# Row-sum kernel: rows regrouped into three DRAM blocks, with a separate buffer for the leading row and a new schedule of early stores

A Trainium2 kernel in Tile, reviewed for correctness before it was run.

## The reference

~~~python
import numpy as np
def setup_inputs():
    batch, seq, dim = 32, 512, 1024
    return {
        "x": np.random.randn(batch, seq, dim).astype(np.float32),
    }
def reference(x: np.ndarray) -> np.ndarray:
    return np.sum(x, axis=-1).astype(np.float32)
import numpy as _np_drawn
_drawn = setup_inputs
def setup_inputs():
    _np_drawn.random.seed(54002051)
    return _drawn()
~~~

## The kernel before

This version passed the check below.

~~~python
import concourse.bass as bass
import concourse.tile as tile
from concourse import bass_utils, mybir
F32 = mybir.dt.float32
ADD = mybir.AluOpType.add
COPY = mybir.ActivationFunctionType.Copy
X = mybir.AxisListType.X
BODY = 80
Z = 48
G = 16
BUFS = 3
ACT_ROWS = 7
CUT = 544
CUTS = (0, 9, 13, 15)
EARLY = 2
def row_sums(nc, x: bass.AP, out: bass.AP):
    P = nc.NUM_PARTITIONS
    x_flat = x.flatten_outer_dims()
    R, D = x_flat.shape
    C = R // P
    assert R % P == 0 and C == BODY + Z and BODY % G == 0 and Z % G == 0
    out_flat = out.rearrange("a (b c) -> (a b c)", c=1)
    def block(r0, n):
        x_b = x_flat[r0 : r0 + P * n].rearrange("(p c) d -> p (c d)", p=P)
        out_b = out_flat[r0 : r0 + P * n].rearrange("(p c) -> p c", p=P)
        return x_b, out_b
    x_a, out_a = block(0, BODY)
    x_z, out_z = block(P * BODY, Z)
    def sbuf(name, n):
        return nc.alloc_sbuf_tensor(name, [P, n], F32)
    xt = [sbuf(f"xt{i}", G * D) for i in range(BUFS)]
    tail = sbuf("tail", D + 16)
    pairs = [sbuf(f"pairs{i}", D // 2) for i in range(3)]
    res_a = sbuf("res_a", BODY)
    res_z = sbuf("res_z", Z)
    z0 = Z - G
    names = [f"slot{i}" for i in range(BUFS)] + ["first", "piece0", "piece1", "piece2", "tail0"]
    names += ["tail1", "vec", "act", "early_store", "store"]
    sems = {n: nc.alloc_semaphore(n) for n in names}
    slots = [sems[f"slot{i}"] for i in range(BUFS)]
    vec, act = sems["vec"], sems["act"]
    numbers = [s.num for s in sems.values()]
    assert numbers == list(range(numbers[0], numbers[0] + len(numbers)))
    count = {"vec": 0, "act": 0}
    def rows_dve(t, j, n, res, c):
        nc.vector.tensor_reduce(
            out=res[:, c : c + n],
            in_=t[:, j * D : (j + n) * D].rearrange("p (j d) -> p j d", d=D),
            axis=X,
            op=ADD,
        ).then_inc(vec, 1)
        count["vec"] += 1
    def rows_act(t, j, n, res, c):
        for i in range(n):
            v = t[:, (j + i) * D : (j + i + 1) * D]
            nc.scalar.activation(
                out=v, in_=v, func=COPY, accum_out=res[:, c + i : c + i + 1]
            ).then_inc(act, 1)
            count["act"] += 1
    def pairs_dve(t, a, b, acc, pairs):
        h = (a + b) // 2
        nc.vector.tensor_tensor_reduce(
            out=pairs[:, 0 : h - a], in0=t[:, a:h], in1=t[:, h:b], scale=1.0, scalar=0.0,
            op0=ADD, op1=ADD, accum_out=acc,
        ).then_inc(vec, 1)
        count["vec"] += 1
    n_bufs = (C - G) // G
    freed = {}
    loads = []
    for b in range(n_bufs):
        x_b, c = (x_a, b * G) if b * G < BODY else (x_z, b * G - BODY)
        parts = [(0, G, slots[b % BUFS])] if b else [(0, 1, sems["first"]), (1, G, slots[0])]
        for i, j, s in parts:
            loads.append((b, xt[b % BUFS][:, i * D : j * D], x_b[:, (c + i) * D : (c + j) * D], s))
    last = xt[n_bufs % BUFS]
    for k, (i, j) in enumerate(zip(CUTS, CUTS[1:])):
        loads.append((n_bufs, last[:, i * D : j * D], x_z[:, (z0 + i) * D : (z0 + j) * D], sems[f"piece{k}"]))
    for k, (i, j, gap) in enumerate(((0, CUT, 0), (CUT, D, 16))):
        e = (Z - 1) * D
        loads.append((0, tail[:, i + gap : j + gap], x_z[:, e + i : e + j], sems[f"tail{k}"]))
    nc.vector.memset(tail[:, CUT + 15 : CUT + 16], 0.0).then_inc(vec, 1)
    count["vec"] += 1
    nc.vector.wait_ge(sems["first"], 16)
    for b in range(n_bufs):
        a = ACT_ROWS if b == n_bufs - 1 else 0
        nc.vector.wait_ge(slots[b % BUFS], 16 * (b // BUFS + 1))
        res, c = (res_a, b * G) if b * G < BODY else (res_z, b * G - BODY)
        rows_dve(xt[b % BUFS], 0, G - a, res, c)
        freed[b] = count["vec"]
        if a:
            nc.scalar.wait_ge(slots[b % BUFS], 16 * (b // BUFS + 1))
            rows_act(xt[b % BUFS], G - a, a, res, c + G - a)
    body_vec, body_act = count["vec"], count["act"]
    for k in range(2):
        i, j = CUTS[k], CUTS[k + 1]
        h = (j - i) // 2
        nc.vector.wait_ge(sems[f"piece{k}"], 16)
        rows_dve(last, i, h, res_z, z0 + i)
        nc.scalar.wait_ge(sems[f"piece{k}"], 16)
        rows_act(last, i + h, j - i - h, res_z, z0 + i + h)
    nc.scalar.wait_ge(sems["piece2"], 16)
    rows_act(last, 14, 1, res_z, z0 + 14)
    nc.vector.wait_ge(sems["piece2"], 16)
    pairs_dve(last, 13 * D, 14 * D, res_z[:, z0 + 13 : z0 + 14], pairs[2])
    nc.vector.wait_ge(sems["tail0"], 16)
    pairs_dve(tail, 0, CUT, tail[:, CUT + 14 : CUT + 15], pairs[0])
    nc.vector.wait_ge(sems["tail1"], 16)
    nc.vector.wait_ge(vec, count["vec"])
    pairs_dve(tail, CUT + 14, D + 16, res_z[:, Z - 1 : Z], pairs[1])
    for b, dst, src, s in loads:
        if b >= BUFS:
            nc.sync.wait_ge(vec, freed[b - BUFS])
        nc.sync.dma_start(out=dst, in_=src).then_inc(s, 16)
    nc.sync.wait_ge(sems["tail0"], 16)
    nc.sync.wait_ge(vec, body_vec)
    nc.sync.wait_ge(act, body_act)
    nc.sync.dma_start(out=out_a, in_=res_a[:, :]).then_inc(sems["early_store"], 16)
    nc.sync.dma_start(out=out_z[:, 0:z0], in_=res_z[:, 0:z0]).then_inc(sems["early_store"], 16)
    nc.sync.wait_ge(vec, count["vec"])
    nc.sync.wait_ge(act, count["act"])
    nc.sync.dma_start(out=out_z[:, z0:Z], in_=res_z[:, z0:Z]).then_inc(sems["store"], 16)
    nc.sync.wait_ge(sems["early_store"], 32)
    nc.sync.sem_clear(range(numbers[0], sems["store"].num))
    nc.sync.wait_ge(sems["store"], 16).then_inc(sems["store"], -16)
def kernel_body(tc: tile.TileContext, x: bass.AP, out: bass.AP):
    tc.close()
    tc.compile()
    nc = tc.nc
    row_sums(nc, x, out)
    sp = mybir.EngineType.SP
    fn = nc.m.functions[0]
    entry, body = None, None
    for blk in fn.blocks:
        ops = [i for i in blk.instructions if i.engine == sp]
        if entry is None:
            entry = blk
        elif any(i.opcode == "DMACopy" for i in ops):
            body = blk
            break
    code = list(body.instructions)
    loads = [i for i in code if i.engine == sp and i.opcode == "DMACopy"][:EARLY]
    for load in loads:
        assert not load.sync_info.on_wait
        code.remove(load)
    body.instructions = code
    code = list(entry.instructions)
    at = next(k for k, i in enumerate(code) if i.engine == sp and i.opcode == "Drain")
    code[at:at] = loads
    entry.instructions = code
_INS = ['x']
_OUTS = [((32, 512), 'float32')]
def kernel(**inputs):
    import numpy as _np
    import concourse.bacc as _bacc
    import concourse.tile as _tile
    from concourse import mybir as _mybir
    from concourse.bass_utils import run_bass_kernel_spmd as _run
    nc = _bacc.Bacc("TRN2", target_bir_lowering=False, num_devices=1)
    arrays, args = {}, []
    for name in _INS:
        a = _np.ascontiguousarray(inputs[name])
        if a.dtype.kind in "iu":
            a = a.astype(_np.int64)
        arrays[f"in_{name}_dram"] = a
        args.append(nc.dram_tensor(f"in_{name}_dram", a.shape, _mybir.dt.from_np(a.dtype), kind="ExternalInput").ap())
    for i, (shape, dtype) in enumerate(_OUTS):
        dt = _mybir.dt.from_np(_np.dtype(dtype))
        args.append(nc.dram_tensor(f"out_{i}_dram", shape, dt, kind="ExternalOutput").ap())
    with _tile.TileContext(nc) as tc:
        kernel_body(tc, *args)
    r = _run(nc, [arrays], core_ids=[0])
    got = tuple(r.results[0][f"out_{i}_dram"] for i in range(len(_OUTS)))
    return got[0]
~~~

## The change

The rows are split into blocks of 65, 15 and 48 rows per partition. The first row per partition gets its own small buffer `lead` and its own reduction, so VectorE can start as soon as that short load lands and every later load is one transfer of up to 16 rows. A `groups` list of (block, column, rows) drives the loads and reductions through the same three rotating buffers. The finished sums of all three blocks are stored early, gated on the last piece load instead of the first tail load, so that only the final 16 columns remain for the end.

~~~diff
--- before.py
+++ after.py
@@ -4,10 +4,9 @@
 F32 = mybir.dt.float32
 ADD = mybir.AluOpType.add
 COPY = mybir.ActivationFunctionType.Copy
 X = mybir.AxisListType.X
-BODY = 80
-Z = 48
+BLOCKS = (65, 15, 48)
 G = 16
 BUFS = 3
 ACT_ROWS = 7
 CUT = 544
@@ -17,23 +16,25 @@
     P = nc.NUM_PARTITIONS
     x_flat = x.flatten_outer_dims()
     R, D = x_flat.shape
     C = R // P
-    assert R % P == 0 and C == BODY + Z and BODY % G == 0 and Z % G == 0
+    assert R % P == 0 and C == sum(BLOCKS)
     out_flat = out.rearrange("a (b c) -> (a b c)", c=1)
-    def block(r0, n):
-        x_b = x_flat[r0 : r0 + P * n].rearrange("(p c) d -> p (c d)", p=P)
-        out_b = out_flat[r0 : r0 + P * n].rearrange("(p c) -> p c", p=P)
-        return x_b, out_b
-    x_a, out_a = block(0, BODY)
-    x_z, out_z = block(P * BODY, Z)
+    xs, outs = [], []
+    r0 = 0
+    for n in BLOCKS:
+        xs.append(x_flat[r0 : r0 + P * n].rearrange("(p c) d -> p (c d)", p=P))
+        outs.append(out_flat[r0 : r0 + P * n].rearrange("(p c) -> p c", p=P))
+        r0 += P * n
     def sbuf(name, n):
         return nc.alloc_sbuf_tensor(name, [P, n], F32)
     xt = [sbuf(f"xt{i}", G * D) for i in range(BUFS)]
+    lead = sbuf("lead", D)
     tail = sbuf("tail", D + 16)
     pairs = [sbuf(f"pairs{i}", D // 2) for i in range(3)]
-    res_a = sbuf("res_a", BODY)
-    res_z = sbuf("res_z", Z)
+    sums = [sbuf(f"res{i}", n) for i, n in enumerate(BLOCKS)]
+    x_z, res_z = xs[-1], sums[-1]
+    Z = BLOCKS[-1]
     z0 = Z - G
     names = [f"slot{i}" for i in range(BUFS)] + ["first", "piece0", "piece1", "piece2", "tail0"]
     names += ["tail1", "vec", "act", "early_store", "store"]
     sems = {n: nc.alloc_semaphore(n) for n in names}
@@ -63,16 +64,21 @@
             out=pairs[:, 0 : h - a], in0=t[:, a:h], in1=t[:, h:b], scale=1.0, scalar=0.0,
             op0=ADD, op1=ADD, accum_out=acc,
         ).then_inc(vec, 1)
         count["vec"] += 1
-    n_bufs = (C - G) // G
+    groups = []
+    for k, n in enumerate(BLOCKS):
+        c = 1 if k == 0 else 0
+        end = n - G if k == len(BLOCKS) - 1 else n
+        while c < end:
+            m = min(G, end - c)
+            groups.append((k, c, m))
+            c += m
+    n_bufs = len(groups)
     freed = {}
-    loads = []
-    for b in range(n_bufs):
-        x_b, c = (x_a, b * G) if b * G < BODY else (x_z, b * G - BODY)
-        parts = [(0, G, slots[b % BUFS])] if b else [(0, 1, sems["first"]), (1, G, slots[0])]
-        for i, j, s in parts:
-            loads.append((b, xt[b % BUFS][:, i * D : j * D], x_b[:, (c + i) * D : (c + j) * D], s))
+    loads = [(0, lead[:, :], xs[0][:, 0:D], sems["first"])]
+    for b, (k, c, m) in enumerate(groups):
+        loads.append((b, xt[b % BUFS][:, 0 : m * D], xs[k][:, c * D : (c + m) * D], slots[b % BUFS]))
     last = xt[n_bufs % BUFS]
     for k, (i, j) in enumerate(zip(CUTS, CUTS[1:])):
         loads.append((n_bufs, last[:, i * D : j * D], x_z[:, (z0 + i) * D : (z0 + j) * D], sems[f"piece{k}"]))
     for k, (i, j, gap) in enumerate(((0, CUT, 0), (CUT, D, 16))):
@@ -80,17 +86,17 @@
         loads.append((0, tail[:, i + gap : j + gap], x_z[:, e + i : e + j], sems[f"tail{k}"]))
     nc.vector.memset(tail[:, CUT + 15 : CUT + 16], 0.0).then_inc(vec, 1)
     count["vec"] += 1
     nc.vector.wait_ge(sems["first"], 16)
-    for b in range(n_bufs):
+    rows_dve(lead, 0, 1, sums[0], 0)
+    for b, (k, c, m) in enumerate(groups):
         a = ACT_ROWS if b == n_bufs - 1 else 0
         nc.vector.wait_ge(slots[b % BUFS], 16 * (b // BUFS + 1))
-        res, c = (res_a, b * G) if b * G < BODY else (res_z, b * G - BODY)
-        rows_dve(xt[b % BUFS], 0, G - a, res, c)
+        rows_dve(xt[b % BUFS], 0, m - a, sums[k], c)
         freed[b] = count["vec"]
         if a:
             nc.scalar.wait_ge(slots[b % BUFS], 16 * (b // BUFS + 1))
-            rows_act(xt[b % BUFS], G - a, a, res, c + G - a)
+            rows_act(xt[b % BUFS], m - a, a, sums[k], c + m - a)
     body_vec, body_act = count["vec"], count["act"]
     for k in range(2):
         i, j = CUTS[k], CUTS[k + 1]
         h = (j - i) // 2
@@ -110,17 +116,18 @@
     for b, dst, src, s in loads:
         if b >= BUFS:
             nc.sync.wait_ge(vec, freed[b - BUFS])
         nc.sync.dma_start(out=dst, in_=src).then_inc(s, 16)
-    nc.sync.wait_ge(sems["tail0"], 16)
+    nc.sync.wait_ge(sems["piece2"], 16)
     nc.sync.wait_ge(vec, body_vec)
     nc.sync.wait_ge(act, body_act)
-    nc.sync.dma_start(out=out_a, in_=res_a[:, :]).then_inc(sems["early_store"], 16)
-    nc.sync.dma_start(out=out_z[:, 0:z0], in_=res_z[:, 0:z0]).then_inc(sems["early_store"], 16)
+    for k, n in enumerate(BLOCKS):
+        end = z0 if k == len(BLOCKS) - 1 else n
+        nc.sync.dma_start(out=outs[k][:, 0:end], in_=sums[k][:, 0:end]).then_inc(sems["early_store"], 16)
     nc.sync.wait_ge(vec, count["vec"])
     nc.sync.wait_ge(act, count["act"])
-    nc.sync.dma_start(out=out_z[:, z0:Z], in_=res_z[:, z0:Z]).then_inc(sems["store"], 16)
-    nc.sync.wait_ge(sems["early_store"], 32)
+    nc.sync.dma_start(out=outs[-1][:, z0:Z], in_=res_z[:, z0:Z]).then_inc(sems["store"], 16)
+    nc.sync.wait_ge(sems["early_store"], 16 * len(BLOCKS))
     nc.sync.sem_clear(range(numbers[0], sems["store"].num))
     nc.sync.wait_ge(sems["store"], 16).then_inc(sems["store"], -16)
 def kernel_body(tc: tile.TileContext, x: bass.AP, out: bass.AP):
     tc.close()
~~~

## The check

The check is the build for the chip, then a run in the instruction-level simulator with its race detector on. The run must end, and the outputs must be finite and agree with the reference within bounds. The ways it can end:

A. it passes
B. a data race: two accesses to the same memory (SBUF, PSUM or DRAM) that nothing orders, a PSUM bank conflict among them
C. a semaphore race: a wait that different increments can meet, or an increment or clear that is not ordered with a wait and can change what the wait sees
D. deadlock or hang: instructions wait on each other for ever, whether the build finds the cycle, the simulator stops, or the run times out
E. NaN or inf turns up in an output or on the way
F. wrong values: finite, but they differ from the reference by more than the check allows
G. a read of memory that was never written or still holds another tile's data, or an access out of bounds
H. the build refuses the kernel: no space, an operand or instruction that the hardware rules do not allow, or a check of the builder such as low-precision accumulation
I. the chip stops the program with an error

## The review, before the run

**Coverage.** `BLOCKS` sums to 128 and C is 16384/128 = 128. The `groups` loop gives (0,1,16), (0,17,16), (0,33,16), (0,49,16), (1,0,15), (2,0,16), (2,16,16), so `n_bufs` is 7 as before. Rows per partition are 1 (lead) + 64 + 15 + 32 + 16 (pieces and tail) = 128. Every column of the three `sums` tensors is written once. The last block still starts at row 80·128, so `x_z`, `z0 = 32` and the tail offsets are unchanged.

**Slot reuse.** Group b uses `xt[b % 3]`, and `last` is `xt[1]`, previously held by groups 1 and 4. The memset makes vec 1 and the lead reduction makes it 2, so `freed[b]` is 3+b. Loads 3 to 6 wait for vec 3, 4, 5 and 6. The pieces wait for `freed[4]` = 7, which is the end of the 15-row group 4. The lead reduction is counted before `freed[0]`, so no threshold is one short. ScalarE reads only group 6's `xt[0]`, which is never reloaded, and `last`.

**Load semaphores.** Slot0 receives groups 0, 3 and 6 with waits 16, 32 and 48. Slot1 receives groups 1 and 4, and slot2 groups 2 and 5, with waits 16 and 32. A second load on a slot is issued only after VectorE has passed the earlier wait and finished its reduction, so two loads never share a slot semaphore in flight. `first` belongs to the lead load alone.

**Hoisted loads.** `EARLY = 2` now moves the lead load and all of group 0. Both have b = 0 and so no wait, and the assert on `on_wait` holds. Their destinations, `lead` and `xt[0]`, are disjoint, and nothing touched them earlier.

**Early stores.** They read `sums[0]`, `sums[1]` and `res_z[:, 0:32]`. `wait_ge(vec, body_vec)` covers every VectorE write there, and `wait_ge(act, body_act)` covers columns 25 to 31 from ScalarE. Later writes go to columns 32 to 47, which are disjoint. Replacing `tail0` by `piece2` changes only when the stores may issue; no store reads `tail`.

**Clear at the end.** Sync no longer waits on `tail0` itself. VectorE waits on it before a `pairs_dve` whose increment is in the final `wait_ge(vec, count["vec"])`, so the increment and that wait precede `sem_clear`. `tail1` and `first` already depended on the same kind of chain. The three early stores add 48, matching `16 * len(BLOCKS)`. `store` stays outside the cleared range.

**Tail arithmetic.** The gap memset, the accumulator at `CUT + 14` and the `wait_ge(vec, count["vec"])` before the final pair sum are untouched.

**Shapes.** `rows_dve(lead, 0, 1, sums[0], 0)` reduces [128,1,1024] to [128,1]. A count-1 middle dimension is new here but legal. Group loads have at most 64 KiB per partition, a size already used; the 15-row load is also familiar. Store rows of 260 and 60 bytes are small, but 64-byte rows already passed.

**Numerics.** The lead row uses the same fp32 VectorE reduction as its neighbours, and the order of addition within a row is unaffected.

**Least trusted place: SBUF space.** The three `xt` take 196608 bytes per partition, `lead` 4096, `tail` 4160, `pairs` 6144 and the results 512, or 211520 in total. The Trainium skill's SBUF page gives about 208 KiB usable, or 212992 bytes, after the descriptor scratch. About 1.4 KiB remains; padding the 260-byte and 60-byte tensors to 32 bytes costs 32 more. It fits unless builder constants take over a kilobyte. The earlier version proves only 207424 bytes.

**Deadlock.** Sync issues every load before it waits on `piece2`, and each load's `freed` wait needs only earlier loads. No cycle exists.

Chances: A 88%, B 2%, C 2%, D 1%, E 0.5%, F 1%, G 0.5%, H 4.5%, I 0.5%.

Forecast: A

## The result

The version passed the check. It also gave the right result on a Trainium2 chip.

## Why

The change adds a 4 KiB buffer, alters the counts on two semaphores and makes the group sizes uneven. Each of these places keeps an order that can be read from the code.

**Rotating buffers.** `groups` yields seven entries, with sizes 16, 16, 16, 16, 15, 16, 16. On `vec` the memset makes 1, the lead reduction 2, and the reduction of group b makes 3+b. `freed[b] = count["vec"]` records exactly that number, because `rows_dve(lead, 0, 1, sums[0], 0)` passes through the same counter. Loads 3 to 6 therefore wait for 3 to 6, and the pieces, which go to `xt[1]`, wait for 7, when group 4 has been reduced. Had the lead reduction raised `vec` without being counted, every threshold would be one too low. Load 3 could then overwrite `xt[0]` while group 0 was still being read.

**The 15-row group.** Group 4 fills 15 of the 16 rows of `xt[1]`; the last row still holds group 1's data. The load takes `0 : m * D`, and the reduction `rows_dve(xt[b % BUFS], 0, m - a, sums[k], c)` takes the same `m`. A leftover `G` there would have asked for a stale row and for a sixteenth column of a 15-column result.

**Slot semaphores.** Group 0 now raises slot 0 with one load of 16 rows, where the earlier version sent rows 1 to 15 on it and row 0 on `first`. The waits 16, 32 and 48 on slot 0 match its three loads. Each later load on a slot is issued only after the previous wait on that slot has been met and the reduction behind it has finished, so no partial count from a later load can satisfy an earlier wait.

**Early stores and the clear.** Three stores now raise `early_store`, 48 in all, and `wait_ge(sems["early_store"], 16 * len(BLOCKS))` follows that number. With the old constant 32, the wait could have passed while increments were still arriving, and `sem_clear` would have been unordered with them. The stores read only columns finished by `body_vec` = 9 and `body_act` = 7; what is written to the result tensors later lies in columns 32 to 47 of `res_z`.

**The dropped wait on `tail0`.** Sync no longer waits on it directly, but VectorE waits on it before a `pairs_dve`, and the final `wait_ge(vec, count["vec"])` needs all 14 increments. Both the arrival of `tail0` and VectorE's wait on it thus precede the clear. ScalarE's waits on slot 0 and the pieces are ordered the same way by `wait_ge(act, count["act"])`, which needs 15.

**Hoisted loads.** `EARLY = 2` used to move the first row and the rest of group 0; it now moves `lead` and all of group 0. Both have b = 0, so the loop puts no `wait_ge` before either. The assert on `on_wait` looks only at waits carried by the load itself; a `wait_ge` issued as its own instruction ahead of a load might not show there, so the list order has to be read.

**Space.** The declared tensors come to 211520 bytes per partition, 4096 more than before. The pass shows that they fit; it does not show how much room is left.

The evidence does not settle whether the new schedule is faster, as no timing is shown. The slips named above were not run.

## On a chip

This version did give the right result on a Trainium2 chip, so what a simulator pass leaves open was answered for that run. The DMA page of the Trainium skill says that only the full 16 means all data landed, and that loads in flight on one semaphore can meet an early wait. The code avoids this by spacing the loads of each slot and by waiting for the full 48 on `early_store`; behaviour over many chip runs is not shown.

## The review in hindsight

The forecast was right. The deciding steps were the counts: "The lead reduction is counted before `freed[0]`, so no threshold is one short", and the three early stores that "add 48, matching `16 * len(BLOCKS)`". The replaced `tail0` wait was also followed to its end, through VectorE's wait and the final `vec` count, before it was called safe.

The space sum of 211520 bytes was worked out with numbers and set against 212992, and the place was rightly kept as the least trusted; the build confirmed the fit.

There are two small gaps. The paragraph on the clear names only the VectorE chain; ScalarE's waits on `slots[0]` and the pieces also have to precede `sem_clear`, and `nc.sync.wait_ge(act, count["act"])` is the line that orders them. The 15-row load is passed over as "also familiar" under shapes, without noting that the sixteenth row of `xt[1]` then holds old data and that `m` in the reduction is what keeps it out.

## What to carry to other kernels

When uniform groups become uneven, check that load, reduction and result column all use the same size, since a reused slot keeps old rows past the short load. When an instruction or a store is added, recount every threshold taken from that semaphore, above all the one that guards a clear. When a direct wait is removed before a clear, find another chain that orders both the increments and every engine's waits ahead of it. Add up the memory per partition whenever a buffer is added to a kernel that is nearly full.
